# A change to a kernel

A Trainium2 kernel in raw Bass. Each change is traced through the code before it is run; then its result is given, and at the end why.

## The inputs

From the reference program:

~~~python
D_MODEL = 1024
BATCH = 1
SEQ = 512
DEPTH = 1
DEC_BATCH = 1
DEC_SEQ = 32
PAST_LEN = 512
CHUNK = 64
GLA_HEADS = 4
GLA_DV = D_MODEL // 2 // GLA_HEADS
GLA_DK = GLA_DV // 2
GLA_GATE_RANK = 16
GLA_TAU = 16.0
GLA_WIDTH = GLA_HEADS * GLA_DV
SWA_HEAD_DIM = 64
SWA_Q_HEADS = D_MODEL // 2 // SWA_HEAD_DIM
SWA_KV_HEADS = 2
SWA_GROUP = SWA_Q_HEADS // SWA_KV_HEADS
SWA_WIDTH = SWA_Q_HEADS * SWA_HEAD_DIM
WINDOW = 128
WINDOW_CHUNKS = WINDOW // CHUNK
MIX_WIDTH = GLA_WIDTH + SWA_WIDTH
N_GROUPS = 4
EXPERTS_PER_GROUP = 8
EXPERT_FF = 256
TOP_K_INNER = 2
DEEPNORM_ALPHA = (2.0 * DEPTH) ** 0.25
DEEPNORM_BETA = (8.0 * DEPTH) ** -0.25
LN_EPS = 1e-5
NEG_INF = -1e30
IN_SPLITS = (GLA_HEADS * GLA_DK, GLA_HEADS * GLA_DK, GLA_WIDTH, GLA_WIDTH, GLA_GATE_RANK,
             SWA_WIDTH, SWA_KV_HEADS * SWA_HEAD_DIM, SWA_KV_HEADS * SWA_HEAD_DIM)
IN_WIDTH = sum(IN_SPLITS)
kernel_name = "hymba_gla_swa_sink_hmoe_deepnorm_adaln_stream_step"
~~~

The reference program's inputs, by name, type and shape:

~~~text
x_prompt: float32 [1, 512, 1024]
x_sample: float32 [1, 32, 1024]
c_prompt: float32 [1, 1024]
c_sample: float32 [1, 1024]
state_gla: float32 [1, 1, 4, 64, 128]
cache_swa_k: float32 [1, 1, 128, 2, 64]
cache_swa_v: float32 [1, 1, 128, 2, 64]
ada_w: float32 [1, 1024, 6144]
ada_b: float32 [1, 6144]
w_in: float32 [1, 1024, 2320]
gla_a2_w: float32 [1, 16, 256]
gla_a2_b: float32 [1, 256]
gla_norm_w: float32 [1, 128]
swa_sinks: float32 [1, 8]
w_o: float32 [1, 1024, 1024]
ln1_g: float32 [1, 1024]
ln1_b: float32 [1, 1024]
router_g_w: float32 [1, 1024, 4]
router_g_b: float32 [1, 4]
router_e_w: float32 [1, 4, 1024, 8]
router_e_b: float32 [1, 4, 8]
moe_w_gate: float32 [1, 4, 8, 1024, 256]
moe_w_up: float32 [1, 4, 8, 1024, 256]
moe_w_down: float32 [1, 4, 8, 256, 1024]
ln2_g: float32 [1, 1024]
ln2_b: float32 [1, 1024]
~~~

## The kernel

This version passes the check below. Parts that the changes do not touch are left out, as marked.

~~~python
import concourse.bass as bass
from concourse import mybir
from contextlib import ExitStack
def hymba_stream_step(nc, x_prompt, x_sample, c_prompt, c_sample, state_gla, cache_swa_k, cache_swa_v,
                      ada_w, ada_b, w_in, gla_a2_w, gla_a2_b, gla_norm_w, swa_sinks, w_o, ln1_g, ln1_b,
                      router_g_w, router_g_b, router_e_w, router_e_b, moe_w_gate, moe_w_up, moe_w_down,
                      ln2_g, ln2_b,
                      y_prompt, y_sample, state_prompt, k_prompt, v_prompt, state_sample, k_sample, v_sample):
    f32, i32, bf16 = mybir.dt.float32, mybir.dt.int32, mybir.dt.bfloat16
    f32r = mybir.dt.float32r
    ALU = mybir.AluOpType
    ACT = mybir.ActivationFunctionType
    AX = mybir.AxisListType
    P = 128
    D = x_prompt.shape[2]
    KD = D // P
    LP, LS = x_prompt.shape[1], x_sample.shape[1]
    T = LP + LS
    NP = LP // P
    NT = NP + 1
    ROWS = [P] * NP + [LS]
# ... lines 22 to 29 left out
    E = NG * NE
# ... lines 31 to 40 left out
    C = 64
    PAIRS = 2 * T
    NOV = PAIRS // (C + 1)
    OVT = (T - 1) // C
    NBLK = E + NOV
# ... lines 46 to 48 left out
    HALF = D // 2
# ... lines 50 to 80 left out
    ctx = ExitStack()
    with ctx:
        def sb(name, shape, dt=f32):
            return ctx.enter_context(nc.sbuf_tensor(name, shape, dt))
        def sem(name):
            return ctx.enter_context(nc.semaphore(name))
        bank = [ctx.enter_context(nc.psum_tensor(f"bank{i}", [P, 512], f32)) for i in range(8)]
        def place_r(name, shape):
            with nc.sbuf_tensor(name, shape, f32r) as t:
# ... lines 90 to 93 left out
        x_tok = sb("x_tok", [P, NT, D])
        biasH = sb("biasH", [P, NQ, KW])
        ln2 = biasH[:, :, :].rearrange("p h n -> p (h n)").rearrange("p (a n) -> p a n", a=2)
        skT = sb("skT", [P, LP + WIN + LS])
# ... lines 98 to 101 left out
        S = sb("S", [P, NCH + 3, 2, DV])
# ... lines 103 to 121 left out
        block_hot = svt[:, :, :].rearrange("p j n -> p (j n)")[:, 0:2 * NT * NBLK].rearrange("p (i n) -> p i n", i=2 * NT)
# ... lines 123 to 125 left out
        before = sb("before", [P, P])
# ... lines 127 to 138 left out
        stat = sb("stat", [P, 2, 16])
# ... lines 140 to 142 left out
        second_row = rt[:, 9, 0:NBLK]
# ... lines 144 to 146 left out
        ent = sb("ent", [P, NBLK])
        wts = sb("wts", [P, 2, NT])
        tokv = sb("tokv", [P, 2, NT])
        srci = sb("srci", [P, NBLK], i32)
        dsti = sb("dsti", [P, NBLK], i32)
        wsl = modrt[:, 2 * D - 2 * NBLK:2 * D].rearrange("p (a b) -> p a b", a=2)
        ovi = sb("ovi", [1, 2 + NOV], i32)
        early = ExitStack()
        def early_sb(name, shape):
            return early.enter_context(nc.sbuf_tensor(name, shape, f32))
# ... lines 157 to 180 left out
        ytmp = areaC[:, D:2 * D]
        ln1 = areaC[:, 2 * D:4 * D].rearrange("p (a n) -> p a n", a=2)
        LATE = (R - 2) * 3 * KD * UC - (KD * T + 8 * GW)
        h2 = areaC[:, LATE:LATE + 2 * D].rearrange("p (a n) -> p a n", a=2)
# ... lines 185 to 190 left out
        modP = [area_b(2 + i)[:, 0:D] for i in range(3)]
# ... lines 192 to 199 left out
        modS = [rows_late[:, 3 * HALF:3 * HALF + D], modrt[:, 0:D], modrt[:, D:2 * D]]
# ... lines 201 to 221 left out
            "qk_done", "scores_ready", "max_ready", "probs_exp", "probs_ready", "P_transposed", "PT_evacuated",
            "pv_done", "mixT_swa"))
        s_mod, s_modb, s_ln1, s_ln2, s_kc = sem("mod_stored"), sem("mod_rows"), sem("ln1_rows"), sem("ln2_rows"), sem("cache_loaded")
        pe_y, y_ev, v_ready, v_ln, h2_ready, h2_st = (sem(n) for n in (
            "out_proj_done", "out_proj_read", "var_ready", "rstd_ready", "h2_ready", "h2_stored"))
        h2_st = [h2_st, sem("h2_stored1")]
        pe_ht, ht_ev, pe_rt, rt_ev = sem("h2_transposed"), sem("h2T_evacuated"), sem("logits_done"), sem("logits_read")
        r_ex0, r_ex, oh_ready, pe_rank, extra_ready, pe_start, hot_ready, pe_tbl, tbl_ready, ov_ready = (sem(n) for n in (
            "router_diffs", "router_exps", "onehots_ready", "ranks_done", "extra_blocks", "starts_done",
            "slot_onehots", "table_done", "table_ready", "overflow_ready"))
        s_g = [sem("rows_gathered0"), sem("rows_gathered1")]
        s_sc = [sem("rows_scattered0"), sem("rows_scattered1")]
        pe_xe, xe_ev, sg_done, hid_done, pe_hT, hT_ev, y_ev2 = (sem(n) for n in (
            "xe_transposed", "xe_evacuated", "silu_done", "hid_done", "hid_transposed", "hidT_evacuated", "ye_evacuated"))
        w_gu = [sem(f"gate_up_loaded{k}") for k in range(R)]
        w_dn = [sem(f"down_loaded{k}") for k in range(R)]
        pe_gu = [sem(f"gate_up_done{k}") for k in range(R)]
        pe_dn = [sem(f"down_done{k}") for k in range(R)]
# ... lines 240 to 246 stand in the diff
        gates = sem("output_gates")
        gt2_ev = sem("gt2_evacuated")
        sc_ready = sem("scale_shift_ready")
        h_high, h_low, ga_high = sem("h_high_parts"), sem("h_low_parts"), sem("ga_high")
        s_early = [sem(f"mod_weights_early{i}") for i in range(NEARLY)]
        s_gtw = [sem("gt2_weights0"), sem("gt2_weights1")]
        iw_h, iw_l = sem("proj_weights_high"), sem("proj_weights_low")
        s_gt1, s_gt2, s_mods = sem("gt1_rows"), sem("gt2_rows"), sem("mod_rows_sample")
        block = ctx.enter_context(nc.Block())
        def tok(j):
            return slice(P * j, P * j + ROWS[j])
        SUM_BANKS = [(0, 1), (2, 3), (4, 7), (5, 6), (0, 1)]
        def shift_of(k, b):
            return shsc[:, 2 * k + b:2 * k + b + 1]
        def scale_of(k, b):
            return shsc[:, 2 * (KD + k) + b:2 * (KD + k) + b + 1]
        def place(n):
            return PLACE[n]
# ... lines 265 to 312 left out
        def freed(n):
# ... lines 314 to 316 left out
            if kind == "wo":
                return (wo_used, u + 1) if u < KD // 2 - 1 else (pe_y, NT)
# ... lines 319 to 337 left out
        def _(sp):
            sp.dma_start(crow[0:KD, :], c_prompt[0, :].rearrange("(k p) -> k p", p=P)).then_inc(s_c, 16)
            sp.dma_start(crow[KD:2 * KD, :], c_sample[0, :].rearrange("(k p) -> k p", p=P)).then_inc(s_c, 16)
            sp.dma_start(adab[:, :], ada_b[0, :].rearrange("(u n) -> u n", n=UC)).then_inc(s_adab, 16)
            for n, (kind, u) in enumerate(units):
                if n == 2:
                    sp.dma_start(x_tok[:, 0:NP, :], x_prompt[0].rearrange("(j p) n -> p j n", p=P)).then_inc(s_x, 16)
                    sp.dma_start(x_tok[0:LS, NP, :], x_sample[0]).then_inc(s_x, 16)
                if n == number[("wo", 0)]:
                    sp.wait_ge(pe_tok, len(TOK))
                    for b in range(2):
                        sp.dma_start(gt2_tiles[0][b].rearrange("p (k n) -> p k n", k=KD // 2), ada_half(NA2 + b)).then_inc(s_gtw[0], 16)
                    sp.dma_start(x_tok[:, 0:NP, :], x_prompt[0].rearrange("(j p) n -> p j n", p=P)).then_inc(s_x, 16)
                    sp.dma_start(x_tok[0:LS, NP, :], x_sample[0]).then_inc(s_x, 16)
                if n == number[("gr0", 0)]:
                    sp.dma_start(rw[:, :, 0:NG], cols(router_g_w[0], 0, NG)).then_inc(s_misc2, 16)
                    for g in range(NG):
                        sp.dma_start(rw[:, :, NG + g * NE:NG + (g + 1) * NE], cols(router_e_w[0, g], 0, NE)).then_inc(s_misc2, 16)
                    sp.dma_start(rb[:, 0:NG], router_g_b.to_broadcast([P, NG])).then_inc(s_misc2, 16)
                    sp.dma_start(rb[:, NG:NG + E], router_e_b.rearrange("o g e -> o (g e)").to_broadcast([P, E])).then_inc(s_misc2, 16)
                if former(n) is not None:
                    sp.wait_ge(*freed(former(n)))
                if n in EARLY_AT:
                    i = EARLY_AT[n]
                    if i >= 1:
                        sp.wait_ge(pe_mod, NPAIR1 + i)
                    for b in range(2):
                        sp.dma_start(early_tiles[b].rearrange("p (k n) -> p k n", k=KD // 2),
                                     ada_half(NA1 + 2 * i + b)).then_inc(s_early[i], 16)
                for g, src in unit_src(kind, u):
# ... lines 368 to 374 left out
                    else:
                        dst = slot_view(n, KD)
                    sp.dma_start(dst, src).then_inc(full[place(n)], 16)
            def load(e, k, r):
                dst = piece(k, r).rearrange("p (h k n) -> p h k n", h=2, k=4) if r < 2 else piece(k, r).rearrange("p (f n) -> p f n", f=NF)
                sp.dma_start(dst, expert_src(e, r)).then_inc(w_gu[k] if r < 2 else w_dn[k], 16)
            sp.wait_ge(*freed(former(N0)))
            sp.dma_start(gt2_tiles[1][0].rearrange("p (k n) -> p k n", k=KD // 2), ada_half(NA2 + 2)).then_inc(s_gtw[1], 16)
            sp.wait_ge(pe_mod, NPAIR2 + 1)
            sp.dma_start(gt2_tiles[1][1].rearrange("p (k n) -> p k n", k=KD // 2), ada_half(NA2 + 3)).then_inc(s_gtw[1], 16)
            for e, r in ORDER:
                k, n = e % R, e // R
                if e < 2:
                    p = 3 * e + r
                    if p in SPARE:
                        sp.wait_ge(pe_mod, SPARE[p])
                    else:
# ... lines 392 to 398 stand in the diff
                    sp.wait_ge(pe_dn[k], n)
# ... lines 400 to 407 stand in the diff
                        sp.wait_ge(pe_gu[k], b // R)
                        load(e, k, 0)
                        load(e, k, 1)
                        sp.wait_ge(pe_dn[k], b // R)
                        load(e, k, 2)
            for a in range(2):
                sp.wait_ge(s_sc[a], pairs * 16 + 16 * (E // 2))
            rows2 = yb_d.rearrange("(k t h) n -> t k (h n)", k=2, h=2)
            for j in range(NT):
                sp.dma_start(ring[0:ROWS[j], j, :].rearrange("p (k n) -> p k n", k=2),
                             rows2[P * j:P * j + ROWS[j], :, :]).then_inc(s_fin[j], 16)
            for j in range(NT):
                sp.wait_ge(f_o, j + 1)
                dst = y_prompt[0, P * j:P * (j + 1), :] if j < NP else y_sample[0]
                sp.dma_start(dst, x_tok[0:ROWS[j], j, :]).then_inc(s_out, 16)
            sp.wait_ge(s_out, 16 * NT)
        NCONST, NSLOT = 24, 30
        @block.gpsimd
        def _(pool):
            chain = [0]
            def link(ins):
                chain[0] += 1
                ins.then_inc(pl, 1)
                pool.wait_ge(pl, chain[0])
# ... lines 432 to 449 left out
            link(pool.memset(z[:, NP, :], 0.0))
# ... lines 451 to 475 left out
            pool.dma_start(v_prompt[0, 0].rearrange("t h d -> t (h d)"), svt[:, NP - 1, :]).then_inc(s_kv, 16)
            for dst, old, new in ((k_sample, kc[LS:P, :], skt[0:LS, 1, :]), (v_sample, svt[LS:P, NP, :], svt[0:LS, NP + 1, :])):
                d = dst[0, 0].rearrange("t h d -> t (h d)")
                pool.dma_start(d[0:WIN - LS, :], old).then_inc(s_kv, 16)
                pool.dma_start(d[WIN - LS:WIN, :], new).then_inc(s_kv, 16)
# ... lines 481 to 489 left out
            def prompt_rows(a, loaded):
                c = slice((a + 2) * D, (a + 3) * D)
                pool.dma_start(modP[a], mod_d[0:1, c].to_broadcast([P, D])).then_inc(loaded, 16)
            def sample_rows(a):
                c = slice((a + 2) * D, (a + 3) * D)
                pool.dma_start(modS[a][0:LS, :], mod_d[1:2, c].to_broadcast([LS, D])).then_inc(s_mods, 16)
# ... lines 496 to 504 left out
            pool.dma_start(ln1[:, 0, :], ln1_g.to_broadcast([P, D])).then_inc(s_ln1, 16)
            pool.dma_start(ln1[:, 1, :], ln1_b.to_broadcast([P, D])).then_inc(s_ln1, 16)
# ... lines 507 to 510 left out
            pool.wait_ge(pe_y, NT)
# ... lines 512 to 521 left out
            def gather(b, a):
                pool.indirect_dma_start(
                    out=xg[:, a, :], out_offset=None, in_=h2_d[:, :],
                    in_offset=bass.IndirectOffsetOnAxis(ap=srci[:, b:b + 1], axis=0),
                    bounds_check=2 * T - 1, oob_is_err=False).then_inc(s_g[a], 16)
            def scatter(b, a):
                pool.wait_ge(y_ev2, b + 1)
                pool.indirect_dma_start(
                    out=yb_d[:, :], out_offset=bass.IndirectOffsetOnAxis(ap=dsti[:, b:b + 1], axis=0),
                    in_=ye[:, a, :], in_offset=None,
                    bounds_check=4 * KSTEP - 1, oob_is_err=False).then_inc(s_sc[a], 16)
            gather(0, 0)
            gather(1, 1)
            pool.wait_ge(ov_ready, 1)
            pairs = pool.value_load(ovi[0:1, 0:1], min_val=0, max_val=NOV // 2)
            for e in range(E + 2):
                if e < E:
                    pool.wait_ge(pe_xe, e + 1)
# ... lines 540 to 547 stand in the diff
                            gather(b + 2, b % 2)
                    for b in (E + 2 * i, E + 2 * i + 1):
                        scatter(b, b % 2)
            for a in range(2):
                pool.wait_ge(s_g[a], 16 * (E // 2) + 16)
        @block.scalar
        def _(act):
            chain = [0]
            def link(ins):
                chain[0] += 1
                ins.then_inc(ac, 1)
                act.wait_ge(ac, chain[0])
            act.wait_ge(pl, NCONST)
            act.wait_ge(pe_c, 1)
            act.activation(cx[:, :], bank[0][:, 0:2 * KD], ACT.Exp, scale=-1.0).then_inc(c_ex, 1)
            act.dma_start(wga[:, :, :], cols(w_in[0], O_GA, RANK)).then_inc(s_misc, 16)
            act.dma_start(a2w[:, :], gla_a2_w[0]).then_inc(s_misc, 16)
            act.dma_start(a2b[:, :], gla_a2_b.to_broadcast([P, H * DK])).then_inc(s_misc, 16)
# ... lines 566 to 568 left out
            act.dma_start(svt[:, NP, :], cache_swa_v[0, 0].rearrange("t h d -> t (h d)")).then_inc(s_misc, 16)
# ... lines 570 to 624 left out
            def win(j):
                return (P, KW) if j == 0 else (0, KW) if j < NP else (0, WIN + LS)
# ... lines 627 to 636 left out
            def evac_pt(j):
                r = ROWS[j]
                nb = 1 if j == 0 else 2
                for f in range(4):
# ... lines 641 to 644 left out
                    if j < NP:
                        act.activation(PT[:, 2 * f:2 * f + 2, 0:nb, 0:r], src, ACT.Copy).then_inc(pt_ev, 1)
                    else:
                        link(act.activation(PT[:, 2 * f:2 * f + 2, 0, 0:r], src[:, :, 0, :], ACT.Copy))
                        act.activation(PT[0:LS, 2 * f:2 * f + 2, 1, 0:r], src[0:LS, :, 1, :], ACT.Copy).then_inc(pt_ev, 1)
# ... lines 650 to 694 left out
                    mix_stats(j - 1)
            def rstd(j):
                act.wait_ge(v_ready, j + 1)
                v = stat[0:ROWS[j], j % 2, 13:14]
                act.activation(v, v, ACT.Sqrt, bias=epst[0:ROWS[j], 0:1]).then_inc(v_ln, 1)
            def evac_h2(j):
                r = ROWS[j]
                act.wait_ge(h2_ready, j + 1)
                act.dma_start(h2_d.rearrange("(t h) n -> t (h n)", h=2)[P * j:P * j + r, :], h2[0:r, j % 2, :]).then_inc(h2_st[j % 2], 16)
                for half in range(2):
                    act.wait_ge(pe_ht, 2 * j + half + 1)
                    if half == 0:
                        act.wait_ge(pe_rt, j)
                    act.activation(h2Tt[:, 4 * half:4 * half + 4, 0:r],
                                   bank[5 + half][:, 0:4 * r].rearrange("p (k t) -> p k t", k=4), ACT.Copy).then_inc(ht_ev, 1)
            def evac_gt2(i):
                act.wait_ge(pe_mod, NPAIR2 + i + 1)
                act.activation(gt2st[:, i * P:(i + 1) * P], bank[(6, 3)[i]][0:98, 0:P], ACT.Copy).then_inc(gt2_ev, 1)
# ... lines 713 to 718 stand in the diff
                if j >= 1:
# ... lines 720 to 732 stand in the diff
            def evac_hT(a, w):
                act.wait_ge(pe_hT, w)
                act.activation(hT2[:, a, :], bank[4][:, 0:P], ACT.Copy).then_inc(hT_ev, 1)
            act.wait_ge(pe_y, NT)
            act.wait_ge(h2_ready, NT)
            act.wait_ge(pe_rt, NT)
            for e in range(E + 1):
                if e < E:
                    silu(e % 2, e + 1, (pe_gu[e % R], e // R + 1))
                if e >= 1:
# ... lines 743 to 750 stand in the diff
                        evac_hT(b % 2, b + 1)
            for j in range(NT):
                v = stat[0:ROWS[j], j % 2, 13:14]
                act.wait_ge(f_v, j + 1)
                act.activation(v, v, ACT.Sqrt).then_inc(f_l, 1)
        @block.tensor
        def _(pe):
            pe.wait_ge(pl, NCONST)
            pe.wait_ge(s_c, 32)
            pe.transpose(bank[0][:, 0:2 * KD], crow[:, :], ident[0:2 * KD, 0:2 * KD]).then_inc(pe_c, 1)
            pe.wait_ge(cs_ready, 1)
            pe.wait_ge(s_adab, 16)
            cs3 = csT[:, :].rearrange("p (b k) -> p b k", b=2)
            def wait_unit(n):
                pe.wait_ge(full[place(n)], full_count(n))
            def ada(p, bk):
                if NPAIR1 <= p < NPAIR1 + NEARLY:
                    pe.wait_ge(s_early[p - NPAIR1], 32)
# ... lines 769 to 789 left out
            for q in range(2 * NT):
# ... lines 791 to 794 left out
                for k in range(4):
                    kk = 4 * half + k
                    mm = pe.transpose(bank[1 + q % 2][:, k * r:(k + 1) * r], x_tok[0:r, j, kk * P:(kk + 1) * P], ident[0:r, 0:r])
# ... lines 798 to 897 left out
            def qk(j, g):
                r = ROWS[j]
                k0, k1 = (0, P) if j == 0 else (P * (j - 1), P * (j + 1)) if j < NP else (LP, LP + WIN + LS)
# ... lines 901 to 910 left out
            def key_blocks(j):
                return [(0, P)] if j == 0 else [(0, P), (P, P)] if j < NP else [(0, P), (P, LS)]
# ... lines 913 to 924 left out
            def pv(j):
# ... lines 926 to 929 left out
                tiles = [0] if j == 0 else [j - 1, j] if j < NP else [NP, NP + 1]
# ... lines 931 to 954 left out
            for j in range(NT + 1):
# ... lines 956 to 961 left out
                if j >= 1:
# ... lines 963 to 967 left out
                    for c in range(2 if i < NP else 1):
# ... lines 969 to 987 left out
            def gla_out(j):
# ... lines 989 to 995 left out
                for par in range(2):
                    for a in range(2):
# ... lines 998 to 1000 left out
                        for c in range(2 if j < NP else 1):
                            n = 2 * j + c if j < NP else NCH + 1
# ... lines 1003 to 1016 left out
            def out_proj(j):
# ... lines 1018 to 1025 left out
                for u in range(KD // 2):
# ... lines 1027 to 1029 left out
                    for kk in range(2):
                        k = 2 * u + kk
                        mix = mixT[:, k, tok(j)] if k < H else mixS[:, k - H, tok(j)]
                        for half in range(2 if j < NP else 0):
                            mm = pe.matmul(bank[1 + 2 * (j % 2) + half][0:r, :], mix, v[:, kk, half * 512:(half + 1) * 512],
                                           start=(k == 0), stop=(k == KD - 1))
                        for t in range(4 if j == NP else 0):
# ... lines 1037 to 1040 left out
                mm.then_inc(pe_y, 1)
# ... lines 1042 to 1056 left out
            def route(j):
                r = ROWS[j]
                pe.wait_ge(h2_ready, j + 1)
                for half in range(2):
                    if j >= 1:
                        pe.wait_ge(ht_ev, 2 * j)
                    for k in range(4):
                        kk = 4 * half + k
                        mm = pe.transpose(bank[5 + half][:, k * r:(k + 1) * r], h2[0:r, j % 2, kk * P:(kk + 1) * P], ident[0:r, 0:r])
# ... lines 1066 to 1095 left out
            for k in range(2):
                for j in range(NT):
                    i = k * NT + j
                    for half in range(2):
                        mm = pe.matmul(bank[7][half * C:(half + 1) * C, 0:NBLK], rank_hot[0:ROWS[j], i, :], block_hot[0:ROWS[j], i, :],
# ... lines 1101 to 1103 left out
            for kind, js in enumerate((range(NP), range(NP, NT))):
                for half in range(2):
                    todo = [(k, j) for k in range(2) for j in js]
                    for k, j in todo:
                        mm = pe.matmul(bank[5 + kind][half * C:(half + 1) * C, 0:NBLK], rank_hot[0:ROWS[j], k * NT + j, :],
                                       weight_hot[0:ROWS[j], k * NT + j, :], start=((k, j) == todo[0]), stop=((k, j) == todo[-1]))
            mm.then_inc(pe_wtb, 1)
            def turn_x(a, gw, free):
                pe.wait_ge(s_g[a], gw)
                if free is not None:
                    pe.wait_ge(xe_ev, free)
                for k in range(4):
                    mm = pe.transpose(bank[a][:, k * P:(k + 1) * P],
                                      xg[:, a, :].rearrange("p (n k) -> p k n", k=4)[:, k, :], ident[:, :])
                mm.then_inc(pe_xe, 1)
            def gate_up(a, k, loaded, rows, hid_free):
                pe.wait_ge(w_gu[k], loaded)
                pe.wait_ge(xe_ev, rows)
# ... lines 1122 to 1141 left out
                w = piece(k, 2).rearrange("p (f n) -> p f n", f=NF)
                for f in range(NF):
                    for c in range(2):
                        mm = pe.matmul(bank[5 + a][c * C:(c + 1) * C, :], hT2[:, a, f * C:(f + 1) * C],
                                       w[:, f, c * HALF:(c + 1) * HALF], start=(f == 0), stop=(f == NF - 1))
                mm.then_inc(pe_dn[k], 1)
            pe.wait_ge(tbl_ready, 1)
            pe.wait_ge(wsl_ready, 2)
            turn_x(0, 16, None)
            for e in range(E + 1):
                if e < E:
                    gate_up(e % 2, e % R, 32 * (e // R + 1), e + 1, e - 1 if e >= 2 else None)
                if e >= 1:
                    turn_h((e - 1) % 2, e, e - 1 if e >= 2 else None)
                if e + 1 < E:
                    turn_x((e + 1) % 2, 16 * ((e + 1) // 2 + 1), e if e >= 1 else None)
                if e >= 1:
                    b = e - 1
# ... lines 1160 to 1174 stand in the diff
                r = ROWS[j]
                for half, out in enumerate(sum_out(j)):
                    pe.matmul(out, ident[0:r, 0:r], x_tok[0:r, j, half * 512:(half + 1) * 512], start=True, stop=False)
            pe.wait_ge(x_al, NT)
            for j in range(3):
                sum_x(j)
            for j in range(NT):
                r = ROWS[j]
                pe.wait_ge(s_fin[j], 16)
                if j >= 3:
                    if j == 4:
                        pe.wait_ge(f_o, 1)
                    sum_x(j)
                for k in range(2):
                    for half, out in enumerate(sum_out(j)):
                        c = k * D + half * 512
                        mm = pe.matmul(out, ident[0:r, 0:r], ring[0:r, j, c:c + 512], start=False, stop=(k == 1))
                mm.then_inc(pe_sum, 1)
        @block.vector
        def _(dve):
            chain = [0]
            def link(ins):
                chain[0] += 1
                ins.then_inc(dv, 1)
                dve.wait_ge(dv, chain[0])
# ... lines 1200 to 1208 left out
            link(dve.tensor_scalar(cx[:, :], cx[:, :], 1.0, None, ALU.add))
            link(dve.reciprocal(cx[:, :], cx[:, :]))
# ... lines 1211 to 1216 left out
            for i in range(2):
# ... lines 1218 to 1221 left out
                dve.tensor_scalar(shsc[:, 2 * KD + KD * i:2 * KD + KD * (i + 1)], bank[0][:, 48 + 8 * i:56 + 8 * i], 1.0, None,
                                  ALU.add).then_inc(sc_ready, 1)
                dve.wait_ge(sc_ready, i + 1)
                if i == 0:
                    dve.wait_ge(ga_high, 1)
                    dve.tensor_tensor(wga_r[:, 1, :, :], wga[:, :, :], wga_r[:, 0, :, :].bitcast(f32), ALU.subtract).then_inc(h_low, 1)
                dve.wait_ge(xt_ev, 2 * NT)
                for k in range(4 * i, 4 * i + 4):
                    dve.wait_ge(h_high, k + 1)
                    for b, cs in ((0, slice(0, LP)), (1, slice(LP, T))):
                        dve.tensor_scalar(hT[:, k, cs], hT[:, k, cs], scale_of(k, b), shift_of(k, b), ALU.mult, ALU.add).then_inc(h_ready, 1)
                    dve.wait_ge(h_ready, 2 * (k + 1))
                    dve.tensor_tensor(hL[:, k, :], hT[:, k, :], hH[:, k, :].bitcast(f32), ALU.subtract).then_inc(h_low, 1)
            def low_unit(q):
                dve.wait_ge(iw_h, q + 1)
                tile = HIGH[q][0] if q in HIGH else q % 2
                dve.tensor_tensor(ring_r[:, place(NA1 + q), :], slot(NA1 + q), wH[tile].bitcast(f32), ALU.subtract).then_inc(iw_l, 1)
# ... lines 1239 to 1241 left out
            for j in range(NT):
                r = ROWS[j]
                dve.wait_ge(pe_z, j + 1)
                dve.tensor_tensor(z[0:r, j, :], bank[7 if j % 2 == 0 else 0][0:r, 0:H * DK], a2b[0:r, :], ALU.add).then_inc(z_ev, 1)
# ... lines 1246 to 1249 left out
            dve.scalar_tensor_tensor(z, z, 0.0, zt, ALU.min, ALU.subtract).then_inc(l_ready, 1)
# ... lines 1251 to 1256 left out
            for a in range(2):
                bp = bc[:, a, 0:LP].rearrange("p (n t) -> p n t", t=CH)
                link(dve.tensor_tensor(ed[:, a, 0:LP].rearrange("p (n t) -> p n t", t=CH),
                                       bcast(bp[:, :, CH - 1:CH], [P, NCH, CH]), bp, ALU.subtract))
                dve.tensor_tensor(ed[:, a, LP:T], bcast(bc[:, a, T - 1:T], [P, LS]), bc[:, a, LP:T], ALU.subtract).then_inc(b_ready, 1)
# ... lines 1262 to 1273 left out
            def evac_tok(m):
# ... lines 1275 to 1278 left out
                if kind == "kv":
                    i = NP + 1 if j == NP else j
                    if j >= NP - 1:
                        link(dve.tensor_copy(skt[0:r, j - NP + 1, :], src[0:r, 0:2 * HD]))
# ... lines 1283 to 1296 left out
            def key_window(j):
                return (P, KW) if j == 0 else (0, KW) if j < NP else (0, WIN + LS)
            def scores(j, g):
# ... lines 1300 to 1305 left out
                for par in range(2):
# ... lines 1307 to 1310 left out
                    dve.scalar_tensor_tensor(sc[0:r, h0:h0 + 2, 0:n],
                                             bank[1 + par][0:r, :].rearrange("p (a n) -> p a n", a=2)[:, :, 0:n],
                                             HD ** -0.5, biasH[0:r, h0:h0 + 2, w0:w1], ALU.mult, ALU.add).then_inc(s_ev, 1)
            def maxima(j):
# ... lines 1315 to 1320 left out
                link(dve.tensor_tensor(es, sinks[0:r, :], mx, ALU.subtract))
                dve.tensor_scalar(nm, mx, -1.0, None, ALU.mult).then_inc(m_ready, 1)
            def normalise(j):
                r = ROWS[j]
                n = P if j == 0 else KW if j < NP else WIN + LS
# ... lines 1326 to 1328 left out
                link(dve.tensor_tensor(rsum, rsum, es, ALU.add))
                link(dve.reciprocal(rsum, rsum))
# ... lines 1331 to 1348 left out
            for j in range(NT):
# ... lines 1350 to 1355 left out
                for c in range(2 if j < NP else 1):
                    n = 2 * j + c
                    s0, s1 = (n, n + 1) if j < NP else (NCH + 1, NCH + 2)
                    for a in range(2):
                        last = dve.scalar_tensor_tensor(S[:, s1, a, :], S[:, s0, a, :], gend[:, a, n:n + 1],
                                                        bank[6 + c][:, a * DV:(a + 1) * DV], ALU.mult, ALU.add)
                        if a == 0 or c == 0 and j < NP:
# ... lines 1363 to 1379 left out
            def gated(j):
# ... lines 1381 to 1384 left out
                link(dve.reciprocal(ss, ss))
                o3 = o.rearrange("p (h v) -> p h v", h=H)
                link(dve.tensor_tensor(o3, o3, bcast(ss.unsqueeze(2), [r, H, DV]), ALU.mult))
                if j >= 1:
                    dve.wait_ge(pe_og, j)
                dve.tensor_tensor(og[0:r, :], o, grg[0:r, j, :], ALU.mult).then_inc(og_ready, 1)
            dve.wait_ge(at_zero, 1)
            for j in range(NT + 2):
                if j < NT:
                    mask(j)
                if j >= 2:
                    gated(j - 2)
                if j in ADA_GLA:
                    mod_evac(ADA_GLA[j], 0)
            dve.wait_ge(s_gt1, 16)
            dve.wait_ge(s_x, 64)
            def ln_stats(x, j, done):
                r = ROWS[j]
                st = stat[0:r, j % 2, :]
# ... lines 1404 to 1415 stand in the diff
                dve.tensor_tensor(lg[0:r, j, :], bank[7][0:r, 0:NG + E], rb[0:r, :], ALU.add).then_inc(rt_ev, 1)
            def residual(j):
# ... lines 1418 to 1425 stand in the diff
                        c = slice(512 * half, 512 * (half + 1))
                        dve.tensor_tensor(ytmp[0:r, c], bank[1 + 2 * (j % 2) + half][0:r, :], md[0][0:r, c], ALU.mult).then_inc(y_ev, 1)
                    dve.wait_ge(y_ev, 2 * (j + 1))
                else:
                    for t in range(4):
                        c = slice(256 * t, 256 * (t + 1))
                        dve.tensor_tensor(ytmp[0:r, c], bank[1 + 2 * (j % 2)][32 * t:32 * t + r, 0:256], md[0][0:r, c], ALU.mult).then_inc(y_ev, 1)
# ... lines 1433 to 1457 stand in the diff
            g, ex = lg[:, :, 0:NG], lg[:, :, NG:NG + E]
            def q5(i):
                return rt[:, i, :].rearrange("p (j e) -> p j e", j=NT)
            def q4(i):
                return rt[:, i, 0:NT * NG].rearrange("p (j e) -> p j e", j=NT)
            def over(i, shape):
                return bcast(rs[:, i, :].unsqueeze(2), shape)
            def first_max(v, mxi, eq, out, n, shape):
                link(dve.tensor_tensor(eq, v, over(mxi, shape), ALU.is_equal))
                link(dve.tensor_tensor(eq, eq, bcast(iow[:, 0:n].unsqueeze(1), shape), ALU.mult))
                link(dve.tensor_reduce(rs[:, 9, :], eq, AX.X, ALU.max))
                link(dve.tensor_tensor(out, eq, over(9, shape), ALU.is_equal))
            dve.wait_ge(rt_ev, NT)
            link(dve.tensor_reduce(rs[:, 0, :], g, AX.X, ALU.max))
            link(dve.tensor_tensor(q4(0), g, over(0, R4), ALU.subtract))
            first_max(g, 0, q4(1), q4(2), NG, R4)
            link(dve.tensor_scalar(q4(2), q4(2), 1e30, -1e30, ALU.mult, ALU.add))
            link(dve.tensor_tensor(ex.rearrange("p j (g e) -> p j g e", g=NG), ex.rearrange("p j (g e) -> p j g e", g=NG),
                                   bcast(q4(2).unsqueeze(3), [P, NT, NG, NE]), ALU.add))
            link(dve.tensor_reduce(rs[:, 3, :], ex, AX.X, ALU.max))
            first_max(ex, 3, q5(6), q5(4), E, R5)
            link(dve.scalar_tensor_tensor(q5(6), q5(4), -2e30, ex, ALU.mult, ALU.add))
            link(dve.tensor_reduce(rs[:, 4, :], q5(6), AX.X, ALU.max))
            first_max(q5(6), 4, q5(7), q5(5), E, R5)
            dve.tensor_tensor(picks[:, :, :], q5(4), q5(5), ALU.add).then_inc(oh_ready, 1)
            dve.tensor_tensor(rs[:, 5, :], rs[:, 4, :], rs[:, 3, :], ALU.subtract).then_inc(r_ex0, 1)
# ... lines 1484 to 1495 left out
            link(dve.tensor_reduce(pick(0), held, AX.X, ALU.add))
            dve.wait_ge(pe_rank, 1)
            link(dve.tensor_tensor(rt[0:E, 9, 0:OVT], bcast(bank[1][0:E, 0:1], [E, OVT]), thr[0:E, :], ALU.is_gt))
            dve.tensor_reduce(extra[:, :], rt[0:E, 9, 0:OVT], AX.X, ALU.add).then_inc(extra_ready, 1)
            ranks = bcast(bank[0][:, 0:NT * E].unsqueeze(1), [P, 2, NT * E])
            link(dve.tensor_tensor(rt[:, 6:8, :], rt[:, 4:6, :], ranks, ALU.mult))
            link(dve.tensor_reduce(pick(1), held, AX.X, ALU.add))
            steps = rt[:, 6, 0:I2 * OVT].rearrange("p (i m) -> p i m", i=I2)
            link(dve.tensor_tensor(steps, wide(1, OVT), tile_over(thr[:, :], OVT), ALU.is_ge))
            link(dve.tensor_reduce(pick(2), steps, AX.X, ALU.add))
            link(dve.scalar_tensor_tensor(pick(3), pick(2), -float(C), pick(1), ALU.mult, ALU.add))
            dve.tensor_tensor(rank_hot, tile_over(iof[:, :], C), wide(3, C), ALU.is_equal)
            dve.wait_ge(pe_start, 1)
            link(dve.tensor_tensor(held3, hots, tile_over(bank[2][:, 0:E], E), ALU.mult))
            link(dve.tensor_reduce(pick(4), held3, AX.X, ALU.add))
            link(dve.scalar_tensor_tensor(pick(4), pick(4), float(E - 1), pick(2), ALU.add, ALU.add))
            link(dve.tensor_tensor(pick(4), pick(4), pick(0), ALU.subtract))
            link(dve.scalar_tensor_tensor(pick(4), pick(2), 1.0, pick(4), ALU.is_ge, ALU.mult))
            link(dve.tensor_tensor(pick(4), pick(4), pick(0), ALU.add))
            link(dve.tensor_tensor(block01, tile_over(iof[:, 0:NBLK], NBLK), wide(4, NBLK), ALU.is_equal))
            dve.tensor_tensor(block_hot, block01, bcast(tokv[:, :, :].rearrange("p k j -> p (k j)").unsqueeze(2), [P, I2, NBLK]),
                              ALU.mult).then_inc(hot_ready, 1)
            dve.wait_ge(r_ex, 1)
            link(dve.tensor_reduce(rs[:, 1, :], q4(0), AX.X, ALU.add))
            link(dve.tensor_scalar(rs[:, 2, :], rs[:, 5, :], 1.0, None, ALU.add))
            link(dve.tensor_tensor(rs[:, 1, :], rs[:, 1, :], rs[:, 2, :], ALU.mult))
            link(dve.reciprocal(wts[:, 0, :], rs[:, 1, :]))
# ... lines 1523 to 1533 stand in the diff
            dve.wait_ge(tbl_ready, 1)
            first = rt[0:1, 6:10, :].rearrange("p i n -> p (i n)")[:, 0:NOV * E].rearrange("p (b e) -> p b e", b=NOV)
            link(dve.tensor_tensor(first, bcast(bank[2][0:1, 1:E + 1].unsqueeze(1), [1, NOV, E]),
                                   bcast(iof[0:1, 0:NOV].unsqueeze(2), [1, NOV, E]), ALU.is_le))
            link(dve.tensor_reduce(ent[0:1, 1:NOV + 1], first, AX.X, ALU.add))
            link(dve.tensor_scalar(ent[0:1, 1:NOV + 1], ent[0:1, 1:NOV + 1], float(E - 1), None, ALU.min))
            link(dve.tensor_scalar(rt[0:1, 6, 0:NOV // 2], bcast(bank[2][0:1, E:E + 1], [1, NOV // 2]), 1.0, 0.5, ALU.mult, ALU.mult))
            link(dve.tensor_tensor(rt[0:1, 6, 0:NOV // 2], rt[0:1, 6, 0:NOV // 2], iof[0:1, 0:NOV // 2], ALU.is_gt))
            link(dve.tensor_reduce(ent[0:1, 0:1], rt[0:1, 6, 0:NOV // 2], AX.X, ALU.add))
            dve.tensor_copy(ovi[0:1, 0:NOV + 1], ent[0:1, 0:NOV + 1]).then_inc(ov_ready, 1)
            def evac_x(a, turned, free):
                dve.wait_ge(pe_xe, turned)
                if free is not None:
                    dve.wait_ge(*free)
                dve.tensor_copy(xT[:, a, :, :], bank[a][:, :].rearrange("p (k n) -> p k n", k=4)).then_inc(xe_ev, 1)
            def hidden(a, ready, free):
                dve.wait_ge(sg_done, ready)
# ... lines 1551 to 1553 left out
            def gated_rows(b, free):
# ... lines 1555 to 1559 left out
                    dve.wait_ge(y_ev2, b)
                y = bank[5 + a][:, :]
                dve.scalar_tensor_tensor(yt[:, :], y, wsl[:, 0, b:b + 1], gtw[:, 0, :], ALU.mult, ALU.mult).then_inc(y_part, 1)
                dve.scalar_tensor_tensor(ye[:, a, :], y, wsl[:, 1, b:b + 1], gtw[:, 1, :], ALU.mult, ALU.mult).then_inc(y_part, 1)
                dve.wait_ge(y_part, 2 * (b + 1))
                dve.tensor_tensor(ye[:, a, :], ye[:, a, :], yt[:, :], ALU.add).then_inc(y_ev2, 1)
            def gate_up_done(b):
                return pe_gu[b % R], b // R + 1
            dve.wait_ge(wsl_ready, 2)
            evac_x(0, 1, None)
            for e in range(E + 1):
                if e + 1 < E:
                    evac_x((e + 1) % 2, e + 2, gate_up_done(e - 1) if e >= 1 else None)
                if e < E:
                    hidden(e % 2, e + 1, e - 1 if e >= 2 else None)
                if e == 1:
                    dve.wait_ge(s_gt2, 64)
                if e >= 1:
# ... lines 1578 to 1589 stand in the diff
            def spread(j):
                st = stat[0:ROWS[j], j % 2, :]
                dve.wait_ge(pe_sum, j + 1)
                link(dve.bn_stats(st[:, 0:6], bank[SUM_BANKS[j][0]][0:ROWS[j], :]))
                link(dve.bn_stats(st[:, 6:12], bank[SUM_BANKS[j][1]][0:ROWS[j], :]))
                link(dve.bn_aggr(st[:, 12:14], st[:, 0:12]))
                link(dve.tensor_scalar(st[:, 13:14], st[:, 13:14], EPS, None, ALU.add))
                dve.reciprocal(st[:, 13:14], st[:, 13:14]).then_inc(f_v, 1)
            def normalised(j):
                x = x_tok[0:ROWS[j], j, :]
                st = stat[0:ROWS[j], j % 2, :]
                for half in range(2):
                    c = slice(half * 512, (half + 1) * 512)
                    link(dve.scalar_tensor_tensor(x[:, c], bank[SUM_BANKS[j][half]][0:ROWS[j], :], st[:, 12:13], ln2[0:ROWS[j], 0, c],
                                                  ALU.subtract, ALU.mult))
                dve.wait_ge(f_l, j + 1)
                dve.scalar_tensor_tensor(x, x, st[:, 13:14], ln2[0:ROWS[j], 1, :], ALU.mult, ALU.add).then_inc(f_o, 1)
            for j in range(NT + 1):
# ... lines 1608 to 1635 left out
~~~

## The check

Each version is built for the chip and then run in the instruction-level simulator with its race detector on. The run must end, and the outputs must be finite and agree with the reference within bounds. A version can fail by a data race, a semaphore race, a deadlock, NaN or inf, wrong values, a read of memory that it has not written, or a refusal by the build. The simulator fills memory that was never written with NaN and refuses most reads of bytes that still belong to an earlier tile. The race detector takes semaphore waits and drains, with what follows from them, as order. Queue order serves between TensorE's matmuls and transposes, except in the row-tile case below; on another engine it does not order a compute instruction's write after an earlier compute instruction's read, whatever the distance. It also counts as data races, when nothing orders them, two engines on one PSUM bank and 32-partition quadrant, reads included; two matmuls from different row tiles of one tiling mode into one bank and quadrant; and two Pool instructions in which different Q7 cores both read or both write the same 16 partitions, the cores being counted from each operand's start partition. A wait on an engine's compute instruction covers its earlier compute instructions. Most reads of SBUF or PSUM bytes last written under another tensor's name are refused, padding included.

## Change 1, to the kernel above

~~~diff
--- before.py
+++ after.py
@@ -240,7 +240,7 @@
         s_fin = [sem(f"final_rows{j}") for j in range(NT)]
         f_v, f_l, f_o = sem("final_var"), sem("final_rstd"), sem("final_out")
         y_part = sem("ye_parts")
-        x_al, pe_sum = sem("x_scaled"), sem("sums_done")
+        x_al, pe_sum, x_norm = sem("x_scaled"), sem("sums_done"), sem("x_normed")
         hotw_ready, pe_wtb, wsl_ready = sem("weight_onehots"), sem("weight_table_done"), sem("slot_weights")
         s_out, s_kv = sem("outputs_stored"), sem("caches_stored")
         at_zero = sem("A_zeroed")
@@ -392,7 +392,7 @@
                         sp.wait_ge(*freed([m for m in range(N0) if PLACE[m] == p][-1]))
                 elif e < R:
                     if r == 0:
-                        sp.wait_ge(*((pe_y, NT), (h2_ready, NP), (h2_ready, NT))[e - 2])
+                        sp.wait_ge(*((pe_y, NT), (h2_ready, NP), (x_norm, NT))[e - 2])
                 elif r < 2:
                     sp.wait_ge(pe_gu[k], n)
                 else:
@@ -400,8 +400,9 @@
                 load(e, k, r)
             sp.wait_ge(ov_ready, 1)
             pairs = sp.value_load(ovi[0:1, 0:1], min_val=0, max_val=NOV // 2)
-            for i in range(NOV // 2):
-                with sp.If(pairs > i):
+            with ExitStack() as taken:
+                for i in range(NOV // 2):
+                    taken.enter_context(sp.If(pairs > i))
                     for b in (E + 2 * i, E + 2 * i + 1):
                         k = b % R
                         e = sp.value_load(ovi[0:1, b - E + 1:b - E + 2], min_val=0, max_val=E - 1)
@@ -540,8 +541,9 @@
                     gather(e + 2, e % 2)
                 if e >= 2:
                     scatter(e - 2, e % 2)
-            for i in range(NOV // 2):
-                with pool.If(pairs > i):
+            with ExitStack() as taken:
+                for i in range(NOV // 2):
+                    taken.enter_context(pool.If(pairs > i))
                     for b in (E + 2 * i, E + 2 * i + 1):
                         if b + 2 < NBLK:
                             pool.wait_ge(pe_xe, b + 1)
@@ -713,6 +715,7 @@
             def scale_x(j):
                 r = ROWS[j]
                 x = x_tok[0:r, j, :]
+                act.wait_ge(x_norm, j + 1)
                 act.activation(x, x, ACT.Copy, scale=ALPHA).then_inc(x_al, 1)
             evac_gt2(0)
             for j in range(NT + 1):
@@ -720,13 +723,15 @@
                     evac_h2(j - 1)
                 if j < NT:
                     rstd(j)
-                if j >= 1:
+                if 1 <= j < NP:
                     scale_x(j - 1)
                 if j == NT:
                     evac_gt2(1)
             act.wait_ge(r_ex0, 1)
             link(act.activation(rt[:, 0, 0:NT * NG], rt[:, 0, 0:NT * NG], ACT.Exp))
             act.activation(rs[:, 5, :], rs[:, 5, :], ACT.Exp).then_inc(r_ex, 1)
+            scale_x(NP - 1)
+            scale_x(NP)
             def silu(a, w, used):
                 act.wait_ge(*used)
                 act.activation(sgl[:, a, :], bank[2 + a][:, 0:P], ACT.Silu).then_inc(sg_done, 1)
@@ -743,8 +748,9 @@
                     evac_hT((e - 1) % 2, e)
             act.wait_ge(ov_ready, 1)
             pairs = act.value_load(ovi[0:1, 0:1], min_val=0, max_val=NOV // 2)
-            for i in range(NOV // 2):
-                with act.If(pairs > i):
+            with ExitStack() as taken:
+                for i in range(NOV // 2):
+                    taken.enter_context(act.If(pairs > i))
                     for b in (E + 2 * i, E + 2 * i + 1):
                         silu(b % 2, None, (pe_gu[b % R], b // R + 1))
                     for b in (E + 2 * i, E + 2 * i + 1):
@@ -1160,15 +1166,20 @@
                     down(b % 2, b % R, 16 * (b // R + 1), b + 1, b - 1 if b >= 2 else None)
             pe.wait_ge(ov_ready, 1)
             pairs = pe.value_load(ovi[0:1, 0:1], min_val=0, max_val=NOV // 2)
-            for i in range(NOV // 2):
-                with pe.If(pairs > i):
-                    for b in (E + 2 * i, E + 2 * i + 1):
-                        turn_x(b % 2, 16 * (b // 2 + 1), b - 1)
+            for b in (E, E + 1):
+                turn_x(b % 2, 16 * (b // 2 + 1), b - 1)
+            pe.wait_ge(xe_ev, E + 2)
+            with ExitStack() as taken:
+                for i in range(NOV // 2):
+                    taken.enter_context(pe.If(pairs > i))
                     for b in (E + 2 * i, E + 2 * i + 1):
                         gate_up(b % 2, b % R, 32 * (b // R + 1), b + 1, b - 1)
                     for b in (E + 2 * i, E + 2 * i + 1):
                         turn_h(b % 2, b + 1, b)
+                        if b + 2 < NBLK:
+                            turn_x(b % 2, 16 * ((b + 2) // 2 + 1), b + 1)
                         down(b % 2, b % R, 16 * (b // R + 1), b + 1, b - 1)
+                    pe.wait_ge(xe_ev, min(E + 2 * i + 4, NBLK))
             def sum_out(j):
                 return [bank[i][0:ROWS[j], :] for i in SUM_BANKS[j]]
             def sum_x(j):
@@ -1404,12 +1415,6 @@
                 link(dve.bn_stats(st[:, 0:6], x[:, 0:512]))
                 link(dve.bn_stats(st[:, 6:12], x[:, 512:D]))
                 dve.bn_aggr(st[:, 12:14], st[:, 0:12]).then_inc(done, 1)
-            def ln_finish(x, j, rows):
-                r = ROWS[j]
-                st = stat[0:r, j % 2, :]
-                link(dve.reciprocal(st[:, 13:14], st[:, 13:14]))
-                link(dve.tensor_scalar(x, x, st[:, 12:13], st[:, 13:14], ALU.subtract, ALU.mult))
-                link(dve.tensor_tensor(x, x, rows[0:r, 0, :], ALU.mult))
             def logits(j):
                 r = ROWS[j]
                 dve.wait_ge(pe_rt, j + 1)
@@ -1418,8 +1423,6 @@
                 r = ROWS[j]
                 md = modP if j < NP else modS
                 x = x_tok[0:r, j, :]
-                if j == NP:
-                    dve.wait_ge(s_mods, 48)
                 dve.wait_ge(pe_y, j + 1)
                 if j < NP:
                     for half in range(2):
@@ -1433,25 +1436,45 @@
                     dve.wait_ge(y_ev, 2 * NP + 4)
                 link(dve.scalar_tensor_tensor(x, x, ALPHA, ytmp[0:r, :], ALU.mult, ALU.add))
                 ln_stats(x, j, v_ready)
+            def joined(md, r):
+                link(dve.scalar_tensor_tensor(ytmp[0:r, :], md[2][0:r, :], 1.0, ln1[0:r, 1, :], ALU.add, ALU.mult))
+                link(dve.tensor_tensor(md[1][0:r, :], md[1][0:r, :], ytmp[0:r, :], ALU.add))
+                link(dve.scalar_tensor_tensor(md[2][0:r, :], md[2][0:r, :], 1.0, ln1[0:r, 0, :], ALU.add, ALU.mult))
             def modulated(j):
                 r = ROWS[j]
                 md = modP if j < NP else modS
                 x = x_tok[0:r, j, :]
-                dve.wait_ge(v_ln, j + 1)
+                st = stat[0:r, j % 2, :]
                 if j == 0:
                     dve.wait_ge(s_ln1, 32)
                     dve.wait_ge(s_modb, 32)
-                ln_finish(x, j, ln1)
-                link(dve.tensor_tensor(x, x, ln1[0:r, 1, :], ALU.add))
+                    joined(modP, P)
+                if j == 1:
+                    dve.wait_ge(s_mods, 48)
+                    joined(modS, LS)
+                dve.wait_ge(v_ln, j + 1)
+                link(dve.reciprocal(st[:, 13:14], st[:, 13:14]))
+                link(dve.tensor_scalar(x, x, st[:, 12:13], st[:, 13:14], ALU.subtract, ALU.mult))
                 if j >= 2:
                     dve.wait_ge(h2_st[j % 2], 16 * (j // 2))
                     dve.wait_ge(pe_ht, 2 * (j - 1))
-                link(dve.scalar_tensor_tensor(h2[0:r, j % 2, :], md[2][0:r, :], 1.0, x, ALU.add, ALU.mult))
+                link(dve.tensor_tensor(h2[0:r, j % 2, :], x, md[2][0:r, :], ALU.mult))
                 dve.tensor_tensor(h2[0:r, j % 2, :], h2[0:r, j % 2, :], md[1][0:r, :], ALU.add).then_inc(h2_ready, 1)
+                if j < NP - 1:
+                    x_scale(j)
+                    x_shift(j)
+            def x_scale(j):
+                x = x_tok[0:ROWS[j], j, :]
+                link(dve.tensor_tensor(x, x, ln1[0:ROWS[j], 0, :], ALU.mult))
+            def x_shift(j):
+                x = x_tok[0:ROWS[j], j, :]
+                dve.tensor_tensor(x, x, ln1[0:ROWS[j], 1, :], ALU.add).then_inc(x_norm, 1)
             for j in range(NT + 1):
                 if j < NT:
                     residual(j)
                     modulated(j)
+                else:
+                    x_scale(NP - 1)
                 if j >= 1:
                     logits(j - 1)
             R5, R4 = [P, NT, E], [P, NT, NG]
@@ -1523,11 +1546,14 @@
             link(dve.tensor_tensor(wts[:, 1, :], wts[:, 0, :], rs[:, 5, :], ALU.mult))
             dve.tensor_tensor(weight_hot, block01, bcast(wts[:, :, :].rearrange("p k j -> p (k j)").unsqueeze(2), [P, I2, NBLK]),
                               ALU.mult).then_inc(hotw_ready, 1)
+            x_shift(NP - 1)
             dve.wait_ge(pe_tbl, 1)
             link(dve.tensor_scalar(ent[:, :], bank[7][:, 0:NBLK], 2.0, halfc[:, 0:1], ALU.mult, ALU.add))
             link(dve.tensor_scalar(second_row, ent[:, :], 2.0 * KSTEP, -2.0 * KSTEP, ALU.is_ge, ALU.mult))
             dve.tensor_tensor(srci[:, :], ent[:, :], second_row, ALU.add).then_inc(tbl_ready, 1)
             link(dve.tensor_copy(dsti[:, :], ent[:, :]))
+            x_scale(NP)
+            x_shift(NP)
             dve.wait_ge(pe_wtb, 1)
             for kind in range(2):
                 dve.tensor_copy(wsl[:, kind, :], bank[5 + kind][:, 0:NBLK]).then_inc(wsl_ready, 1)
@@ -1578,12 +1604,16 @@
                     gated_rows(e - 1, 16 * ((e - 1) // 2) if e >= 3 else None)
             dve.wait_ge(ov_ready, 1)
             pairs = dve.value_load(ovi[0:1, 0:1], min_val=0, max_val=NOV // 2)
-            for i in range(NOV // 2):
-                with dve.If(pairs > i):
-                    for b in (E + 2 * i, E + 2 * i + 1):
-                        evac_x(b % 2, b + 1, gate_up_done(b - 2))
+            for b in (E, E + 1):
+                evac_x(b % 2, b + 1, gate_up_done(b - 2))
+            with ExitStack() as taken:
+                for i in range(NOV // 2):
+                    taken.enter_context(dve.If(pairs > i))
                     for b in (E + 2 * i, E + 2 * i + 1):
                         hidden(b % 2, b + 1, b - 1)
+                    for b in (E + 2 * i + 2, E + 2 * i + 3):
+                        if b < NBLK:
+                            evac_x(b % 2, b + 1, gate_up_done(b - 2))
                     for b in (E + 2 * i, E + 2 * i + 1):
                         gated_rows(b, 16 * (b // 2))
             dve.wait_ge(s_ln2, 32)
~~~

### Trace

1. Hunks, in order.
   - A semaphore `x_norm` is added.
   - The SP load of expert 4 waits `(x_norm, NT)` instead of `(h2_ready, NT)`.
   - On SP, Pool, ACT, PE and DVE the sibling `If` blocks become nested through an `ExitStack`.
   - ACT `scale_x` waits `x_norm`. Its calls for j=3 and 4 move behind the router exponentials.
   - PE turns blocks E and E+1 outside the `If`, turns b+2 inside it, and adds waits on `xe_ev`.
   - DVE drops `ln_finish`. `joined` folds ln1 into `md[1]` and `md[2]`, using `ytmp`. The `s_mods` wait moves to j==1. `x_scale` and `x_shift` finish x later.
   - DVE evacuates E and E+1 outside the `If`, and b+2 inside it.

2. Sizes. T=544, NP=4, NT=5, E=32, NOV=1088//65=16, NBLK=48, and there are 8 conditional pairs. The tuple indexed by `e - 2` has three entries, so R=5.

3. Algebra. The old h2 is (1+md2)·(xhat·g+b)+md1. `joined` sets ytmp=(1+md2)·b, md1=md1+ytmp, md2=(1+md2)·g. The new h2 is xhat·md2+md1, which is the same value up to fp32 rounding. `md[2]` is read for the bias product before it is overwritten, and each of the three instructions is linked. x becomes xhat·g, then +b, as before. ALPHA is applied afterwards by ACT.

4. Is `ytmp` free in `joined`? At j=0, `residual(0)` reads it in a linked `scalar_tensor_tensor`, so the read is complete. `residual(1)` writes it after the linked `joined` add has read it. At j=1 the pattern is the same. All operands are SBUF tiles starting at partition 0, so no operand pair straddles quadrants.

5. Same-engine hazards on x. `h2 = x * md[2]` is linked before `x_scale` writes x. `x_scale` is linked before `x_shift`. `x_scale(3)` sits in the `else` branch at j=5 and `x_shift(3)` follows `weight_hot`, with many links between. `x_scale(4)` and `x_shift(4)` follow `dsti`. Nothing else in the printed DVE code writes those x rows.

6. Count of `x_norm`. `j < NP - 1` gives j=0,1,2 (values 1,2,3), then 4 for j=3 and 5 for j=4. ACT calls `scale_x(j - 1)` for j=1,2,3, needing 1,2,3. The two late calls need 4 and 5. `x_al` still reaches 5, which PE waits for. All increments come from DVE in order, so no wait can be met by a different increment.

7. Can the late calls deadlock? DVE reaches `x_shift(3)` after `r_ex`, which ACT increments before `scale_x(NP - 1)`. DVE reaches `x_shift(4)` after `pe_tbl`. Printed PE work for the table depends on DVE's one-hots, and no printed wait ties it to `x_al` or expert 4's weights. SP blocks on `x_norm` 5 only after issuing experts 0 to 3. No cycle appears.

8. Late reads of `ln1`. It lies in `areaC`, which is reused by expert weights. Could expert 3, released at `h2_ready` 4, overwrite it? The passing kernel reads ln1 at j=4 after that release, so expert 3 cannot cover it without a race already. Expert 4 was released at `h2_ready` 5, where ln1 used to be dead; that gate is now `x_norm` 5, behind the last `x_shift`. It also implies every earlier DVE access to h2, `ytmp` and `modS`. `modP` is last read by `h2_ready` 4, so expert 3's gate still suffices. Whether an unprinted alias lies on ln1 cannot be seen; offset constant `GW` is left out.

9. The wait `s_mods` 48 is now met at j=1, earlier than `residual(4)`. Question: are the three `sample_rows` DMAs issued without needing DVE past j=1? Pool has `pool.wait_ge(pe_y, NT)`. `out_proj(4)` reuses banks 1 and 2, which `residual(2)` reads, so rows issued behind that Pool wait could form a cycle. The calls to `sample_rows` are in omitted lines, either before that wait or after it. The helper is defined next to `prompt_rows`, and the ln1 loads precede the wait. No printed line places the calls behind it. This remains open, and it is the main risk.

10. The moved removal. Taking the wait out of `residual(NP)` leaves `md[0]` of modS read at j=4. The wait at j=1 covers all three rows (48 = 3·16) and is earlier on the same engine, so it is closed. `wsl`, which aliases the end of `modS[2]`, is written after `pe_wtb`, after `modulated(4)`.

11. Turns for blocks 32 and 33. Pool's main loop gathers `e + 2` up to 33 unconditionally, so `s_g[a]` reaches 16·17=272. PE waits 16·(32//2+1)=272. `xe_ev` waits are 31 and 32, meaning blocks 30 and 31 are out of banks 0 and 1. Rows skipped by the bounds check keep earlier gathered data in the same `xg` half, which PE already transposed for block 30 or 31. Nothing unwritten is newly exposed.

12. DVE evacuates 32 after `pe_xe` 33 and `pe_gu[30%5=0]` ≥ 7, which is block 30's count. PE then waits `xe_ev` 34 before the branch. With pairs=0, `sum_x(0)` writes banks 0 and 1 only after DVE has read them.

13. Trip i=0. PE runs gate_up 32 and 33, turn_h 32, turn_x 34 (`s_g[0]` 16·18=288), down 32, turn_h 33, turn_x 35, down 33. Pool, in its own `If`, waits `pe_xe` 33 and 34 and gathers 34 and 35, giving 288 on each side. DVE runs hidden 32 and 33, evac 34 and 35, gated 32 and 33. Does evac 35 starve `down(32)`, which precedes turn_x 35? `down(32)` asks `y_ev2` ≥ 31 and `down(33)` asks 32, both met by the main loop. No cycle. The xT overwrite by evac 34 waits for gate_up 32.

14. A middle trip, i=3. PE turn_x 40 waits `xe_ev` 39, reached before gate_up 38. Pool gather 40 waits `pe_xe` 39 after scatters 36 and 37, whose `y_ev2` 38 DVE supplied at the end of trip 2. `down(38)` asks `y_ev2` 37, also supplied. The closing wait is `xe_ev` 42.

15. Last trip, i=7. Blocks 46 and 47; 48 and 49 are excluded on Pool, PE and DVE alike. The closing wait is min(50,48)=48, already reached. If pairs=k<8, Pool issued gathers through 33+2k, PE turned exactly those and DVE evacuated them, so counts agree.

16. Nesting. `pairs > i` implies `pairs > i-1`, so nested and sibling branches execute the same bodies, and all five engines decide from the same `ovi`. SP and ACT bodies are unaltered. The Trainium skill does not say how deep conditionals may nest.

17. Forecast. The riskiest new access is the late ln1 read against expert 4's load, closed by `(x_norm, NT)`. The residual danger is a deadlock if the sample rows are issued behind `pe_y` NT. Printed lines show no fault, so a pass is expected.

Verdict before the run: it passes the check (chance of passing: 75 in 100).

### Result

The version passed the check. It also gave the right result on a Trainium2 chip.

## Why change 1 passed

A near version failed with a data race:

~~~text
PsumBankConflict: PSUM bank conflict (core 0): PE WRITE(bank0) and the earlier DVE READ(bank0) both use PSUM bank 0, partitions 0-31, and nothing orders them: the earlier instruction is DVE instruction #553 and engine PE is only synchronized with DVE instructions through #552.
Prior Instruction I-7032 : DVE TensorCopy wait:S[gate_up_done4]>=7 out=[dt.float32@xT_set:[[1024, 128], [1, 512]]] in=[dt.float32@bank0_set:[[512, 128], [1, 512]]]  update:S[xe_evacuated]++1
[cut]
~~~

From that version to this one:

~~~diff
--- before.py
+++ after.py
@@ -1169,4 +1169,5 @@
             for b in (E, E + 1):
                 turn_x(b % 2, 16 * (b // 2 + 1), b - 1)
+            pe.wait_ge(xe_ev, E + 2)
             with ExitStack() as taken:
                 for i in range(NOV // 2):
@@ -1179,4 +1180,5 @@
                             turn_x(b % 2, 16 * ((b + 2) // 2 + 1), b + 1)
                         down(b % 2, b % R, 16 * (b // R + 1), b + 1, b - 1)
+                    pe.wait_ge(xe_ev, min(E + 2 * i + 4, NBLK))
             def sum_out(j):
                 return [bank[i][0:ROWS[j], :] for i in SUM_BANKS[j]]
~~~

The easiest place to break was the exit from the conditional pairs. DVE now runs `evac_x` for blocks b+2 inside a trip, reading banks 0 and 1, and PE may then skip every further trip and enter `sum_x(0)`, which writes those banks. Its `pe.wait_ge(x_al, NT)` covers ACT's scaling, not these reads. The line that holds is `pe.wait_ge(xe_ev, min(E + 2 * i + 4, NBLK))`.

The near version lacks it. I-7032 waits `gate_up_done4` >= 7, which is block 34, so it evacuates block 36, at i=1. Before it DVE runs `hidden` for 34 and 35, and `turn_h(35)` likely gives PE its order through #552. `down(35)` asks `y_ev2` 34, which is older still. The writer is not named; likely it is `sum_x(0)` with two pairs taken. In this version the wait at i=1 is 38, covering blocks 36 and 37.

The wait `pe.wait_ge(xe_ev, E + 2)` does the same for blocks 32 and 33 when no pair is taken; no printed run isolates it. In the original kernel each trip evacuated its own blocks and `gate_up` waited for them.

The rule, in the message and the Trainium skill's PSUM page: two engines on one bank and quadrant need order.

The trace in hindsight. The forecast was right. Step 12 decided it for no pairs: DVE has read banks 0 and 1 before `sum_x(0)`. Steps 14 and 15 computed the closing waits 42 and 48 correctly but did not say that they guard `sum_x`, and step 17 named the ln1 reads as the riskiest access.

Step 9 is false in "`out_proj(4)` reuses banks 1 and 2": the printed read for j=4 is `bank[1 + 2 * (j % 2)]`, bank 1 alone, and the `half` loop is empty there. Step 5 is too broad in "Nothing else in the printed DVE code writes those x rows": `residual`, the `tensor_scalar` in `modulated` and later `normalised` also write them. The first two are linked, and `normalised` comes after `spread` has waited for `pe_sum`.

Steps 8 and 9 rested on left-out lines. The pass settles that the `s_mods` wait at j=1 does not hang here, that the late ln1 reads do not race in this run, and that eight nested conditionals build.

To carry over. When a consumer's PSUM read is moved ahead into a conditional trip, check every exit from that trip: the next writer of the bank on another engine needs a wait that covers the prefetched read, because the wait inside the next trip may be skipped.
